# A change to a kernel

A Trainium2 kernel in raw Bass for eight cores. Each change is traced through the code before it is run; then its result is given, and at the end why.

## The inputs

From the reference program:

~~~python
D_MODEL = 2048
BATCH = 4
SEQ = 2048
DEPTH = 1
DEC_BATCH = 4
DEC_SEQ = 8192
N_MEM = 256
D_MIX = D_MODEL
EPS = 1e-6
SSD_WIDTH = D_MIX // 2
SSD_HEAD_DIM = 64
SSD_HEADS = SSD_WIDTH // SSD_HEAD_DIM
SSD_GROUPS = 2
SSD_STATE = 128
SSD_CHUNK = 128
D_CONV = 5
CONV_CH = SSD_WIDTH + 2 * SSD_GROUPS * SSD_STATE
DT_MIN = 1e-3
DT_MAX = 1e-1
ATT_WIDTH = D_MIX // 4
ATT_HEAD_DIM = 64
ATT_HEADS = ATT_WIDTH // ATT_HEAD_DIM
ATT_KV_HEADS = 2
WINDOW = 128
BLOCK = 128
MEM_WIDTH = D_MIX - SSD_WIDTH - ATT_WIDTH
MEM_HEADS = 4
MEM_HEAD_DIM = MEM_WIDTH // MEM_HEADS
IN_SIZES = (CONV_CH, SSD_WIDTH, 2 * SSD_HEADS,
            ATT_HEADS * ATT_HEAD_DIM, ATT_KV_HEADS * ATT_HEAD_DIM, ATT_KV_HEADS * ATT_HEAD_DIM, ATT_WIDTH,
            MEM_WIDTH, MEM_WIDTH)
D_IN = sum(IN_SIZES)
def setup_inputs(seed: int = 0) -> dict:
    key = jax.random.key(seed)
    ks = jax.random.split(key, 24)
    f32 = jnp.float32
    def nrm(k, shape, scale):
        return jax.random.normal(k, shape, f32) * scale
    u = jax.random.uniform(ks[8], (DEPTH, 2, SSD_HEADS), f32)
    dt0 = jnp.exp(u * (math.log(DT_MAX) - math.log(DT_MIN)) + math.log(DT_MIN))
    return {
        'x_prompt': nrm(ks[0], (BATCH, SEQ, D_MODEL), 1.0),
        'x_sample': nrm(ks[1], (DEC_BATCH, DEC_SEQ, D_MODEL), 1.0),
        'mem_prompt': nrm(ks[2], (BATCH, N_MEM, D_MODEL), 1.0),
        'mem_sample': nrm(ks[3], (DEC_BATCH, N_MEM, D_MODEL), 1.0),
        'norm_g': 1.0 + nrm(ks[4], (DEPTH, D_MODEL), 0.02),
        'w_in': nrm(ks[5], (DEPTH, D_MODEL, D_IN), D_MODEL ** -0.5),
        'conv_w': nrm(ks[6], (DEPTH, D_CONV, CONV_CH), D_CONV ** -0.5),
        'conv_b': nrm(ks[7], (DEPTH, CONV_CH), 0.02),
        'dt_bias': dt0 + jnp.log(-jnp.expm1(-dt0)),
        'a_log': jnp.log(jax.random.uniform(ks[9], (DEPTH, 2, SSD_HEADS), f32, minval=1.0, maxval=16.0)),
        'd_skip': 1.0 + nrm(ks[10], (DEPTH, SSD_HEADS), 0.02),
        'ssd_norm_g': 1.0 + nrm(ks[11], (DEPTH, SSD_WIDTH), 0.02),
        'q_norm_g': 1.0 + nrm(ks[12], (DEPTH, ATT_HEAD_DIM), 0.02),
        'k_norm_g': 1.0 + nrm(ks[13], (DEPTH, ATT_HEAD_DIM), 0.02),
        'sink': nrm(ks[14], (DEPTH, ATT_HEADS), 0.5),
        'mem_norm_g': 1.0 + nrm(ks[15], (DEPTH, D_MODEL), 0.02),
        'w_mem_kv': nrm(ks[16], (DEPTH, D_MODEL, 2 * MEM_WIDTH), D_MODEL ** -0.5),
        'mq_norm_g': 1.0 + nrm(ks[17], (DEPTH, MEM_HEAD_DIM), 0.02),
        'mk_norm_g': 1.0 + nrm(ks[18], (DEPTH, MEM_HEAD_DIM), 0.02),
        'w_out': nrm(ks[19], (DEPTH, D_MIX, D_MODEL), D_MIX ** -0.5),
    }
~~~

## The kernel

This version passes the check below. Parts that the changes do not touch are left out, as marked.

~~~python
import numpy as np
from contextlib import ExitStack
import concourse.bass as bass
import concourse.mybir as mybir
from concourse.bass_utils import run_bass_kernel_spmd
F32 = mybir.dt.float32
BF16 = mybir.dt.bfloat16
AF = mybir.ActivationFunctionType
ALU = mybir.AluOpType
AX = mybir.AxisListType
D = 2048
KC = 16
NMEM = 256
EPS = 1e-6
XF, XB, XW, XS, BT, BC, SB, REC = 0, 1024, 2048, 3072, 4096, 4352, 4864, 5888
# ... lines 16 to 27 left out
class Sig:
# ... lines 29 to 38 left out
    def at(self, *event):
        if self.counting:
            return self.sem, self.value.get(event, 0)
        return self.sem, self.value[event]
    def all(self):
        return self.sem, max(self.value.values(), default=0)
# ... lines 45 to 57 left out
    def matmul(self, *a, **k):
        return self
# ... lines 60 to 69 left out
    def tensor_copy(self, *a, **k):
        return self
    def tensor_scalar_mul(self, *a, **k):
        return self
# ... lines 74 to 79 left out
    def memset(self, *a, **k):
        return self
    def dma_start(self, *a, **k):
        return self
    def wait_ge(self, *a, **k):
        return self
    def then_inc(self, *a, **k):
        return self
def build_program(segs):
# ... lines 89 to 94 left out
    def din(name, shape, dt=F32):
        return nc.dram_tensor(name, list(shape), dt, kind="ExternalInput").ap()
    xs = [din(f"x{i}", [T, D]) for i, (T, H) in enumerate(segs)]
    mems = [din(f"mem{i}", [NMEM, D]) for i in range(nseg)]
    w_feat = din("w_feat", [12, 128, KC, 128])
    w_big = din("w_big", [HALVES, 128, 4096])
    w_dt = din("w_dt", [128, KC, 32])
    g_norm = din("g_norm", [128, KC])
    g_ssd = din("g_ssd", [128, 8])
    g_mem = din("g_mem", [128, KC])
    convw_d = din("convw", [128, 12, 5])
    convb_d = din("convb", [128, 12])
    dtb_d = din("dtb", [1, 32])
    alog_d = din("alog", [1, 32])
    dskip_d = din("dskip", [1, 16])
    gq_d = din("gq", [1, 64])
    gk_d = din("gk", [1, 64])
    sink_d = din("sink", [1, 8])
# ... lines 113 to 119 stand in the diff
    ck_st = nc.dram_tensor("ck_st", [n_own, 128, REC], BF16, kind="Internal").ap()
    dt_st = nc.dram_tensor("dt_st", [n_own, 128, 96], F32, kind="Internal").ap()
    with ExitStack() as es:
        def sb(name, shape, dt, stack=es):
            return stack.enter_context(nc.sbuf_tensor(name, list(shape), dt))
        def ps(name, shape, dt):
            return es.enter_context(nc.psum_tensor(name, list(shape), dt))
        sigs = []
        def sig(name, by=1):
            s = Sig(es.enter_context(nc.semaphore(name)), by)
            sigs.append(s)
            return s
        def bank(name):
            s = Bank(es.enter_context(nc.semaphore(name)))
            sigs.append(s)
# ... lines 135 to 162 left out
            cum = sb("cum", [128, 4, 32], F32, sweep_a)
            tot = sb("tot", [128, 4, 32], F32, sweep_a)
            dend = sb("dend", [128, 4, 32], F32, sweep_a)
            onesf = cmat_f[:, 0, :]
            gk_bc = cum[:].rearrange("p c n -> p (c n)")[:, 0:64]
            wdt_f = bg_in[:, 0, 0:512].rearrange("p (k n) -> p k n", n=32)
            wdt = sb("wdt", [128, KC, 32], BF16, sweep_a)
            gn = sb("gn", [128, KC], F32, sweep_a)
            gs = sb("gs", [128, KC], F32, sweep_a)
            gm = sb("gm", [128, KC], F32, sweep_a)
            convw = sb("convw_s", [128, 12, 5], F32, sweep_a)
            convb = sb("convb_s", [128, 12], F32, sweep_a)
        wring = sb("wring", [128, 4, 4096], BF16)
        hnB = sb("hnB", [128, 4, KC, 128], BF16)
        zs = sb("zs", [128, 6, D], BF16)
# ... lines 178 to 184 stand in the diff
        dts = sb("dts", [128, 2, 96], F32)
        X = sb("X", [128, 2, 16, 128], BF16)
        E = sb("E", [128, 16, 128], BF16)
        PT = sb("PT", [128, 2, 3, 512], BF16)
        PmT = sb("PmT", [128, 2, 512], BF16)
        CBm = sb("CBm", [128, 2, 2, 128], BF16)
        yo = sb("yo", [128, 512], F32)
        yg = sb("yg", [128, 1024], F32)
        oall = sb("oall", [128, D], BF16)
        S = sb("S", [128, 1024], F32)
        Sbf = sb("Sbf", [128, 1024], BF16)
# ... lines 196 to 202 stand in the diff
        gmq_bc = sb("gmq_bc", [128, 128], F32)
        ssn = sb("ssn", [128, 2, 8], F32)
        rstdn = sb("rstdn", [128, 2, 8], F32)
        den = sb("den", [128, 4, 4], F32)
        ss2 = sb("ss2", [128, 2], F32)
        rs2 = sb("rs2", [128, 2], F32)
        psA = [ps(f"psA{i}", [128, 512], F32) for i in range(4)]
        psT = ps("psT", [128, 2048], BF16)
        psY = ps("psY", [128, 1024], F32)
        pv = psT[:].rearrange("p (k n) -> p k n", n=128)
        identb = cmat_b[:, 0, :]
        Tf_f, Tb_f = cmat_f[:, 1, :], cmat_f[:, 2, :]
        Tf_b, Tb_b = cmat_b[:, 1, :], cmat_b[:, 2, :]
        Lf_b, Lb_b = cmat_b[:, 3, :], cmat_b[:, 4, :]
        def bc(ap, shape, axis):
# ... lines 218 to 233 left out
        d_alibi = sig("d_alibi", 16)
# ... lines 235 to 252 left out
        p_s = sig("p_s")
# ... lines 254 to 271 left out
        v_par = sig("v_par")
# ... lines 273 to 291 left out
        g_par = sig("g_par")
# ... lines 293 to 296 left out
        AT = [(si, ti) for si in range(nseg) for ti in range(segs[si][0] // 512 - 1, -1, -1)]
        def blocks_of(p):
            si, ti = AT[p]
# ... lines 300 to 307 left out
        for p_ in range(len(AT)):
# ... lines 309 to 314 left out
        for si_, ti_ in AT:
# ... lines 316 to 330 left out
        for si_, ti_ in AT:
# ... lines 332 to 353 left out
        def slot_a(j):
            if j < n_feat:
                si, ti, cb = feat_of[j]
                return AT.index((si, ti)), si, ti, cb
            return len(AT), None, None, j - n_feat
        def dtk(p):
            return AT[p]
        BTL = [(si, ti) for si in range(nseg) for ti in range(own_tiles[si])]
        CH = [(si, ch) for si in range(nseg) for ch in range(own[si])]
        ob_of = {k: n for n, k in enumerate(CH)}
        def keys_of(si, ch):
            NB = segs[si][0] // 128
            return [kb for kb in (ch - 1, ch, ch + 1) if 0 <= kb < NB]
        def kv_no(si, blk):
            return own_base[si] + si + blk
# ... lines 369 to 376 left out
            kvs += nxt
            out += [[(("kv", 0),) + k] for k in kvs]
            out += [[(("q", 0),) + k] for k in nxt]
            if t >= 1:
                out += [[(("o", i),) + k] for i in range(4) for k in blocks_b(t - 1)]
            out += [[(("mq", 0),) + k] for k in nxt]
            out += [[(("z", i),) + k] for i in range(4) for k in nxt]
            return out
        STEPS = ("s0", "s1", "otr", "s2", "s3", "s4", "s5", "s6", "s7", "s8", "s9")
        plan_b = []
        waiting = [[], []]
        def put_slot(units, steps):
            transposes = waiting.pop(0)
            waiting.append([unit for unit in units if unit[0][0] in ("kv", "q", "mq", "mk")])
            for unit in units:
# ... lines 392 to 400 stand in the diff
                put_slot([((kind_, 0), si_, mb_)], [])
        for slot_ in dense_of(-1):
            put_slot(slot_, [])
        put_slot([], [])
        put_slot([], [])
        plan_b.append(("x0",))
        for t_ in range(len(BTL)):
            slots_ = dense_of(t_)
            keys_ = blocks_b(t_)
            for c_ in range(4):
                ob_ = ob_of[keys_[c_]]
                mine_ = slots_[len(slots_) * c_ // 4:len(slots_) * (c_ + 1) // 4]
                steps_ = [(s_, ob_ - 1 if s_ == "otr" else ob_) for s_ in STEPS if s_ != "otr" or ob_]
                if not mine_:
                    put_slot([], steps_)
# ... lines 416 to 418 left out
        plan_b += [("on", len(CH) - 1), ("otr", len(CH) - 1)]
# ... lines 420 to 423 left out
        for stage_ in plan_b:
# ... lines 425 to 436 left out
            if stage_[0] == "ntr":
# ... lines 438 to 447 left out
        for ob_, (si_, ch_) in enumerate(CH):
            kbs_ = keys_of(si_, ch_)
            uses_ = [("cb",)] + [("s", 0, kb) for kb in kbs_[:2]] + [("s", 0, kb) for kb in kbs_[2:]] + [("s", 1, kb) for kb in kbs_]
# ... lines 451 to 487 left out
        def sp_setup(e):
# ... lines 489 to 494 left out
            e.wait_ge(*g_par.at("gs"))
# ... lines 496 to 511 left out
            e.wait_ge(*v_par.at("wdt"))
            sp_bg_in(e, 0)
            sp_bg_in(e, 1)
        def sp_hn(e, n):
            si, b = norm_of[n]
            if b <= own[si]:
                e.wait_ge(*T[0].at("hn", n))
                e.wait_ge(*T[1].at("hn", n))
                e.dma_start(out=hn_st[kv_no(si, b)], in_=hnT[:, norm_slot(n)]).then_inc(*d_hnst[norm_slot(n)](n))
        def sp_chunk(e, kind, si, ch):
            n = chunk_no[si, ch]
            if kind == "tr" and ch < own[si]:
                ob, c, p = ob_of[si, ch], ch % 4, AT.index((si, ch // 4))
                e.wait_ge(*A[2 + conv_no[si, ch // 4, 11] % 2].at("cv", si, ch // 4, 11))
# ... lines 526 to 532 left out
            if kind == "st" and ch <= own[si]:
                e.wait_ge(*a_Sa.at(n))
                e.dma_start(out=ck_st[ob_of[si, ch - 1], :, SB:REC], in_=Sa_bf[:]).then_inc(*d_sb(n))
        def sp_sweep_a(e):
            sp_setup(e)
            for j in range(n_slots):
                p, si, ti, cb = slot_a(j)
                if j < n_feat and p + 1 < len(AT):
# ... lines 541 to 552 left out
        def pe_norm(e, n):
            e.wait_ge(*a_hn.at(n))
            for h in range(2):
                e.wait_ge(*T[h].free_for("hn", n))
                for k in range(8 * h, 8 * h + 8):
                    ins = e.transpose(out=pv[:, k, :], in_=hn[:, k * 128:(k + 1) * 128], identity=identb)
                ins.then_inc(*p_hnT(n, h))
        def pe_feat(e, j):
# ... lines 561 to 570 left out
            for k in range(KC):
                ins = e.matmul(psA[j % 2][:, 0:n * 128].rearrange("p (s n) -> p s n", n=128), lhsT=wf[:, cb, k, :], rhs=hnT[:, s0:s0 + n, k, :],
                               start=k == 0, stop=k == KC - 1)
            ins.then_inc(*p_feat(j))
        def pe_conv(e, si, ti, cb):
# ... lines 576 to 581 left out
            for k in range(5):
                ins = e.matmul(psA[2 + n % 2][:], lhsT=Dw[:, cb, k, :], rhs=u[:, j % 15, k:k + 512], start=k == 0, stop=k == 4)
            ins.then_inc(*p_conv(si, ti, cb))
        def pe_dt(e, p):
            e.wait_ge(*Y[1].free_for("dt", p))
            if p == 0:
                e.wait_ge(*v_par.at("wdt"))
            pd = psY[:, 512:640].rearrange("p (c n) -> p c n", n=32)
            for i in range(4):
                for k in range(KC):
                    ins = e.matmul(pd[:, i, :], lhsT=hnT[:, p % 2 * 4 + i, k, :], rhs=wdt[:, k, :], start=k == 0, stop=k == KC - 1)
            ins.then_inc(*p_dt(p))
        def cum_psum():
            return [psY[:, c:c + 128].rearrange("p (c n) -> p c n", n=32) for c in (512, 640)]
        def pe_cum(e, p):
            e.wait_ge(*v_dt.at("a4", p))
            e.wait_ge(*Y[1].free_for("cum", p))
            if p == 0:
                e.wait_ge(*g_par.at("ones"))
# ... lines 601 to 605 left out
        def pe_chunk_a(e, kind, si, ch):
            n, p, c = chunk_no[si, ch], AT.index((si, ch // 4)), ch % 4
            if kind == "tr":
                e.wait_ge(*A[2 + conv_no[si, ch // 4, 9] % 2].at("cv", si, ch // 4, 9))
                for h, cbs, use in ((0, range(8), "x"), (1, range(8, 10), "bt")):
                    e.wait_ge(*T[h].free_for(use, n))
                    for cb in cbs:
                        ins = e.transpose(out=psT[:, cb * 128:(cb + 1) * 128], in_=cv[:, p % 2, cb, c * 128:(c + 1) * 128], identity=identb)
                    ins.then_inc(*p_ctr(n, h))
            else:
                e.wait_ge(*v_xw.at(n))
                e.wait_ge(*T[1].at("bt", n))
                for g in range(2):
                    e.wait_ge(*Y[g].free_for("S", n))
                    e.matmul(psY[:, g * 512:(g + 1) * 512], lhsT=rec_a[:, n % 2, BT + g * 128:BT + (g + 1) * 128],
                             rhs=xw[:, g * 512:(g + 1) * 512], start=True, stop=True).then_inc(*p_sta(n, g))
        def pe_sweep_a(e):
            e.wait_ge(*v_par.at("cmat"))
            for n in range(4):
                pe_norm(e, n)
            for j in range(n_slots):
                p, si, ti, cb = slot_a(j)
                if j < n_feat:
                    pe_feat(e, j)
                for key in convs_of.get(j, []):
# ... lines 631 to 637 stand in the diff
                for step in chunk_steps.get(j, []):
                    pe_chunk_a(e, *step)
        def act_norm_sq(e, n):
            e.wait_ge(*d_x[n % 2].at(n))
            if n >= 1:
                e.wait_ge(*p_hnT.at(n - 1, 1))
            if n >= 2:
                e.wait_ge(*g_rx.at(n - 2))
            e.activation(out=hn[:], in_=xin[:, n % 2, :], func=AF.Square, accum_out=ssx[:, n % 2:n % 2 + 1]).then_inc(*a_sq(n))
        def act_norm_apply(e, n):
            e.wait_ge(*g_rx.at(n))
            e.activation(out=hn[:], in_=xin[:, n % 2, :], func=AF.Identity, scale=rstdx[:, n % 2:n % 2 + 1]).then_inc(*a_hn(n))
        def act_norm_out(e, n):
            e.wait_ge(*p_hnT.at(n, 1))
            hn_slot_free(e, n)
# ... lines 653 to 667 left out
        def act_conv(e, si, ti, cb):
            n, p = conv_no[si, ti, cb], AT.index((si, ti))
# ... lines 670 to 675 left out
        def stored(p):
            return AT[p][1] < own_tiles[AT[p][0]]
        def last_chunk(p):
            return chunk_no[AT[p][0], 4 * AT[p][1]]
# ... lines 680 to 686 left out
        def act_exps(e, p):
            if p < len(AT):
# ... lines 689 to 700 left out
        def act_chunk_a(e, kind, si, ch):
            n = chunk_no[si, ch]
# ... lines 703 to 712 left out
            elif ch <= own[si]:
# ... lines 714 to 717 left out
        def act_sweep_a(e):
# ... lines 719 to 725 left out
            for j in range(n_slots):
                p, si, ti, cb = slot_a(j)
                ahead = j < n_feat and p + 1 < len(AT)
# ... lines 729 to 738 left out
                if cb == 9 and p < len(AT) or cb == 1 and p == len(AT):
# ... lines 740 to 749 left out
        def dve_Dw(e, cb):
            for k in range(5):
                ins = e.tensor_scalar_mul(out=Dw[:, cb, k, :], in0=cmat_f[:, 0, :], scalar1=convw[:, cb, k:k + 1])
            if cb == 11:
                ins.then_inc(*v_Dw())
# ... lines 755 to 770 left out
        def dve_dts(e, p):
            if p < len(AT):
# ... lines 773 to 785 left out
        def dve_chunk_a(e, kind, si, ch):
            n, p, c = chunk_no[si, ch], AT.index((si, ch // 4)), ch % 4
            if kind == "tr":
# ... lines 789 to 796 left out
                if ch:
# ... lines 798 to 800 left out
                if ch < own[si]:
# ... lines 802 to 807 left out
            else:
                opening = ch == segs[si][0] // 128 - 1
# ... lines 810 to 818 left out
                for g in range(2):
                    gs_ = slice(g * 512, (g + 1) * 512)
# ... lines 821 to 825 left out
        def dve_sweep_a(e):
            e.wait_ge(*d_const.all())
            e.tensor_copy(out=cmat_b[:, 0:3, :], in_=cmat_f[:])
            e.tensor_copy(out=cmat_b[:, 3:5, :], in_=bg_in[:, 1, 0:256].rearrange("p (a n) -> p a n", n=128)).then_inc(*v_par("cmat"))
            e.tensor_tensor(out=wdt[:], in0=wdt_f, in1=bc(gn[:], [128, KC, 32], 2), op=ALU.mult).then_inc(*v_par("wdt"))
            for n in range(4):
                dve_wf(e, n)
                dve_norm_out(e, n)
            e.wait_ge(*a_par.at("sink"))
            e.tensor_scalar_mul(out=A_bc[:], in0=A_bc[:], scalar1=-1.0).then_inc(*v_par("A"))
            e.tensor_scalar_mul(out=esink[:], in0=esink[:], scalar1=2.0)
            e.tensor_tensor(out=gq_bc[:], in0=gq_bc[:], in1=gk_bc, op=ALU.mult).then_inc(*v_par("gains"))
            e.wait_ge(*v_par.at("gains"))
            for j in range(n_slots):
                p, si, ti, cb = slot_a(j)
                if p == 0 and cb < 8:
                    dve_wf(e, cb + 4)
                if j < 12:
                    dve_Dw(e, j)
                if j < n_feat and p + 1 < len(AT) and cb in (1, 3, 5, 7):
# ... lines 846 to 852 stand in the diff
                if cb == 8 and p < len(AT):
                    dve_dt(e, p)
                for step in chunk_steps.get(j, []):
                    dve_chunk_a(e, *step)
                for q in prep_of.get(j, []):
                    dve_bg(e, q)
        def pool_norm(e, n):
            r = rstdx[:, n % 2:n % 2 + 1]
            e.wait_ge(*a_sq.at(n))
            if n >= 2:
                e.wait_ge(*a_hn.at(n - 2))
            e.tensor_scalar(out=r, in0=ssx[:, n % 2:n % 2 + 1], scalar1=1.0 / D, scalar2=EPS, op0=ALU.mult, op1=ALU.add).then_inc(*g_rx("mean", n))
            e.wait_ge(*g_rx.at("mean", n))
            e.tensor_tensor(out=r, in0=r, in1=mhalf[:, 0:1], op=ALU.pow).then_inc(*g_rx(n))
        def pool_u(e, j):
# ... lines 868 to 880 left out
        def pool_sweep_a(e):
            e.memset(mhalf[:], -0.5).then_inc(*g_par("mhalf"))
            e.memset(gs[:], 1.0).then_inc(*g_par("gs"))
            e.wait_ge(*g_par.at("gs"))
            for n in range(4):
                pool_norm(e, n)
            for j in range(n_slots):
                p, si, ti, cb = slot_a(j)
                if j == 12:
                    e.wait_ge(*v_Dw.at())
                    e.memset(onesf, 1.0).then_inc(*g_par("ones"))
                if j < n_feat and p + 1 < len(AT) and cb in (0, 2, 4, 6):
                    pool_norm(e, 4 * p + 4 + cb // 2)
                if j < n_feat:
                    pool_u(e, j)
        def unit_psum(u):
            b = unit_no[u] % 2
            return Y[b], psY[:, b * 512:(b + 1) * 512]
        def unit_ob(u):
# ... lines 900 to 905 stand in the diff
            return rec[:, m % 2, 0:4096].bitcast(F32)
        def ntr_psum(u):
            b = ntr_no[u] % 2
            return T[b], psT[:, b * 1024:b * 1024 + 512]
        def score_split(ob):
            si, ch = CH[ob]
            uses = [(g, kb) for g in range(2) for kb in keys_of(si, ch)]
            return (uses[:2], uses[2:5], uses[5:]) if len(uses) == 6 else (uses[:2], uses[2:], [])
        def opening(ob):
            return CH[ob][1] == 0
        def closing(ob):
            return CH[ob][1] == own[CH[ob][0]] - 1
        def acc(ob, *use):
            return A[acc_of[(ob,) + use]], psA[acc_of[(ob,) + use]]
        def last_reader(n):
            for si in range(nseg):
                if n <= kv_no(si, own[si]):
                    return ob_of[si, min(n - kv_no(si, 0) + 1, own[si] - 1)]
# ... lines 924 to 933 left out
        def sp_hn_back(e, ob):
            si, blk = CH[ob]
            e.dma_start(out=hnB[:, ob % 4], in_=hn_st[kv_no(si, blk)]).then_inc(*d_hn[ob % 4](ob))
        def sp_hn_beyond(e, si):
            e.dma_start(out=hnL[:], in_=hn_st[kv_no(si, own[si])]).then_inc(*d_hn[4](si))
        def sp_rec(e, ob):
            if ob < len(CH):
# ... lines 941 to 943 left out
                    if not opening(ob - 2):
                        e.wait_ge(*v_S.at("mul", ob - 2))
                e.dma_start(out=dts[:, ob % 2, :], in_=dt_st[ob]).then_inc(*d_ck[ob % 2]("steps", ob))
                e.dma_start(out=rec[:, ob % 2, :], in_=ck_st[ob]).then_inc(*d_ck[ob % 2](ob))
        def sp_res(e, n):
            (kind, i), si, blk = res_of[n]
            if n >= 4:
                e.wait_ge(*d_y[n % 4].at(n - 4))
            e.dma_start(out=res[:, n % 4, :], in_=xs[si][blk * 128:(blk + 1) * 128, i * 512:(i + 1) * 512]).then_inc(*d_res[n % 4](n))
        def sp_sweep_b(e):
            e.wait_ge(*p_feat.at(n_feat - 1))
            for s in d_bgout + d_hnst:
                e.wait_ge(*s.all())
            sp_group(e, 0)
            sp_group(e, 1)
# ... lines 959 to 965 stand in the diff
                if m >= 2:
                    e.wait_ge(*a_hn.at("m", m - 2))
                e.dma_start(out=xm(m), in_=mems[si][mb * 128:(mb + 1) * 128, :]).then_inc(*d_xm[m % 2](m))
            sp_hn_beyond(e, 0)
            for ob in range(2):
                e.wait_ge(*a_hn.at("m", len(MEMB) - 2 + ob))
                sp_rec(e, ob)
            for stage in plan_b:
                if stage[0] == "unit":
                    u = stage[1]
                    g = group_no[u]
                    if u == group_first[g] and g:
                        sp_group(e, g + 1)
                    for n, key in res_of.items():
                        if unit_no[key] == unit_no[u] + 2:
# ... lines 981 to 991 left out
        def pe_unit(e, u):
# ... lines 993 to 1014 left out
            for k in range(KC):
                if kind == "kv":
                    ins = e.matmul(psum[:, 0:256], lhsT=src[:, k, :], rhs=wring[:, halves[0] % 4, k * 256:(k + 1) * 256], start=k == 0, stop=k == KC - 1)
                else:
                    ins = e.matmul(psum, lhsT=src[:, k, :], rhs=wring[:, halves[k // 8] % 4, k % 8 * 512:(k % 8 + 1) * 512], start=k == 0, stop=k == KC - 1)
            ins.then_inc(*p_unit(u))
        def pe_ntr(e, u):
            n = norm_unit[u]
            e.wait_ge(*(v_qn.at(n) if u[0][0] in ("kv", "mk") else unit_psum(u)[0].at("unit", u)))
            Tb, psum = ntr_psum(u)
            e.wait_ge(*Tb.free_for("ntr", u))
            for i in range(1 if u[0][0] == "kv" else 4):
                ins = e.transpose(out=psum[:, i * 128:(i + 1) * 128], in_=qn[:, n % 2, i * 128:(i + 1) * 128], identity=identb)
            ins.then_inc(*p_ntr(u))
        def pe_memory(e, m):
            e.wait_ge(*a_hn.at("m", m))
            for h in range(2):
                e.wait_ge(*T[h].free_for("hn", "m", m))
                for k in range(8 * h, 8 * h + 8):
                    ins = e.transpose(out=pv[:, k, :], in_=oall[:, k * 128:(k + 1) * 128], identity=identb)
                ins.then_inc(*p_hnT("m", m, h))
        def pe_scores(e, ob, uses):
            si, ch = CH[ob]
            for g, kb in uses:
# ... lines 1039 to 1047 stand in the diff
                e.wait_ge(*v_X.at(ob, d, hq // 2))
            e.wait_ge(*Ab.free_for("E", ob, hq))
            e.matmul(psum[:].rearrange("p (h n) -> p h n", n=128), lhsT=Lf_b, rhs=X[:, 0, 4 * hq:4 * hq + 4, :], start=True, stop=False)
            e.matmul(psum[:].rearrange("p (h n) -> p h n", n=128), lhsT=Lb_b, rhs=X[:, 1, 4 * hq:4 * hq + 4, :], start=False, stop=True).then_inc(*p_seg(ob, hq))
        def pe_pv(e, ob, g):
            si, ch = CH[ob]
            kbs = keys_of(si, ch)
            Ab, psum = acc(ob, "pv", g)
            e.wait_ge(*acc(ob, "s", g, kbs[-1])[0].at("PT", ob, g, kbs[-1]))
            e.wait_ge(*Ab.free_for("o", ob, g))
            po = psum[:, 0:260].rearrange("p (h n) -> p h n", n=65)
            for r in range(4):
                for n, kb in enumerate(kbs):
                    ins = e.matmul(po[:, r, :], lhsT=PT[:, g, kb - ch + 1, r * 128:(r + 1) * 128], rhs=vaug[:, kv_no(si, kb) % 12, g, :],
                                   start=n == 0, stop=n == len(kbs) - 1)
            ins.then_inc(*p_pv(ob, g))
        def pe_ms(e, ob, mc):
            si, ch = CH[ob]
            Ab, psum = acc(ob, "ms", mc)
            e.wait_ge(*ntr_psum((("mq", 0), si, ch))[0].at("ntr", (("mq", 0), si, ch)))
            e.wait_ge(*Ab.free_for("Pm", ob, mc))
            for h in range(4):
                ins = e.matmul(psum[:, h * 128:(h + 1) * 128], lhsT=mkT[:, si, h, mc * 128:(mc + 1) * 128], rhs=mqT[:, ob % 6, h * 128:(h + 1) * 128],
                               start=True, stop=True)
            ins.then_inc(*p_ms(ob, mc))
        def pe_mpv(e, ob, hp):
            si, ch = CH[ob]
# ... lines 1075 to 1078 left out
            for hh in range(2):
                for mc in range(2):
                    h = 2 * hp + hh
                    ins = e.matmul(po[:, hh, :], lhsT=PmT[:, mc, h * 128:(h + 1) * 128], rhs=mvaug[:, si, mc, h, :], start=mc == 0, stop=mc == 1)
            ins.then_inc(*p_mpv(ob, hp))
        def pe_y(e, ob, g):
# ... lines 1085 to 1088 left out
            e.matmul(psum[:], lhsT=identb, rhs=r[:, XS + g * 512:XS + (g + 1) * 512], start=True, stop=False)
            for h in range(8 * g, 8 * g + 8):
                out = psum[:, (h - 8 * g) * 64:(h - 8 * g + 1) * 64]
                e.matmul(out, lhsT=E[:, h, :], rhs=r[:, XF + h * 64:XF + (h + 1) * 64], start=False, stop=False)
                ins = e.matmul(out, lhsT=X[:, 1, h, :], rhs=r[:, XB + h * 64:XB + (h + 1) * 64], start=False, stop=h == 8 * g + 7)
            ins.then_inc(*p_y(ob, g))
# ... lines 1095 to 1109 left out
        def pe_otr(e, ob):
            e.wait_ge(*a_o.at(ob))
            e.wait_ge(*acc(ob, "mpv", 1)[0].at("mo", ob, 1))
            for h in range(2):
                e.wait_ge(*T[h].free_for("o", ob))
                for k in range(8 * h, 8 * h + 8):
                    ins = e.transpose(out=pv[:, k, :], in_=oall[:, k * 128:(k + 1) * 128], identity=identb)
                ins.then_inc(*p_otr(ob, h))
        def pe_step(e, step, ob):
            r = rec[:, ob % 2]
            if step == "s0":
# ... lines 1121 to 1123 left out
                for g in range(2):
                    ins = e.matmul(psum[:, g * 128:(g + 1) * 128], lhsT=r[:, BC + g * 128:BC + (g + 1) * 128],
                                   rhs=r[:, BC + (2 + g) * 128:BC + (3 + g) * 128], start=True, stop=True)
                ins.then_inc(*p_cb(ob))
                q = ("q", 0), CH[ob][0], CH[ob][1]
                e.wait_ge(*ntr_psum(q)[0].at("ntr", q))
# ... lines 1130 to 1160 left out
        def pe_sweep_b(e):
            e.wait_ge(*g_par.at("aug"))
            e.wait_ge(*v_par.at("alibi"))
            for m in range(len(MEMB)):
                pe_memory(e, m)
            for stage in plan_b:
                if stage[0] == "unit":
                    pe_unit(e, stage[1])
                elif stage[0] == "ntr":
                    pe_ntr(e, stage[1])
                elif stage[0] == "x0":
                    for si, mb in MEMB:
                        e.wait_ge(*ntr_psum((("mk", 0), si, mb))[0].at("ntr", (("mk", 0), si, mb)))
# ... lines 1174 to 1192 left out
        def act_unit(e, u):
# ... lines 1194 to 1203 left out
            else:
                n = norm_unit[u]
                sq_free(e, u)
                if kind == "kv":
                    e.activation(out=sq[:, 0:128], in_=psum[:, 0:128], func=AF.Square, scale=64 ** -0.5).then_inc(*a_usq(n))
                    if kv_no(si, blk) >= 12:
                        e.wait_ge(*p_pv.at(last_reader(kv_no(si, blk) - 12), 1))
                    e.activation(out=vaug[:, kv_no(si, blk) % 12, :, 0:64], in_=psum[:, 128:256].rearrange("p (g d) -> p g d", d=64), func=AF.Copy).then_inc(*a_v(u))
                else:
                    e.activation(out=sq[:], in_=psum, func=AF.Square, scale=head_shape(u)[1] ** -0.5).then_inc(*a_usq(n))
        def act_scores(e, ob, uses):
            si, ch = CH[ob]
            for g, kb in uses:
                Ab, psum = acc(ob, "s", g, kb)
                e.wait_ge(*p_s.at(ob, g, kb))
                if ob:
                    e.wait_ge(*p_pv.at(ob - 1, g))
                e.activation(out=PT[:, g, kb - ch + 1, :], in_=psum[:], func=AF.Exp, scale=0.125).then_inc(*Ab("PT", ob, g, kb))
# ... lines 1222 to 1233 left out
        def act_on(e, ob):
# ... lines 1235 to 1237 left out
            for g in range(2):
                gs_ = slice(g * 512, (g + 1) * 512)
                ins = e.activation(out=oall[:, gs_], in_=yg[:, gs_], func=AF.Identity, scale=rs2[:, g:g + 1])
            ins.then_inc(*a_o(ob))
# ... lines 1242 to 1276 left out
        def act_sweep_b(e):
# ... lines 1278 to 1280 left out
            for stage in plan_b:
# ... lines 1282 to 1289 left out
        def dve_unit(e, u):
            (kind, i), si, blk = u
            Yb, psum = unit_psum(u)
            if kind == "z":
# ... lines 1294 to 1297 left out
                e.scalar_tensor_tensor(out=zs[:, ob % 6, i * 512:(i + 1) * 512], in0=sq[:], scalar=1.0, in1=psum, op0=ALU.add, op1=ALU.mult).then_inc(*Yb("unit", u))
# ... lines 1299 to 1326 left out
                e.tensor_tensor(out=out, in0=p3, in1=by, op=ALU.mult).then_inc(*Yb("unit", u))
                return
            mid, gain = (kt, gq_bc) if kind == "kv" else (yo, gmq_bc)
            m3 = mid[:, 0:nh * hd].rearrange("p (h d) -> p h d", d=hd)
            if n and norm_unit_of[n - 1][0][0] == kind:
                e.wait_ge(*v_qn.at(n - 1))
            e.tensor_tensor(out=m3, in0=p3, in1=by, op=ALU.mult).then_inc(*Yb("unit", u))
            e.wait_ge(*Yb.at("unit", u))
            e.tensor_tensor(out=out, in0=m3, in1=bc(gain[:], [128, nh, hd], 1), op=ALU.mult).then_inc(*v_qn(n))
        def dve_ntr(e, u):
            (kind, i), si, blk = u
            Tb, psum = ntr_psum(u)
            e.wait_ge(*p_ntr.at(u))
            if kind == "mk":
                e.tensor_copy(out=mkT[:, si, :, blk * 128:(blk + 1) * 128], in_=psum.rearrange("p (h n) -> p h n", n=128)).then_inc(*Tb("ntr", u))
            elif kind == "kv":
# ... lines 1343 to 1349 stand in the diff
                if old >= 0:
                    e.wait_ge(*(p_pv.at(old, 1) if kind == "q" else p_ms.at(old, 1)))
                e.tensor_copy(out=qT[:, ob % 8, :] if kind == "q" else mqT[:, ob % 6, :], in_=psum).then_inc(*Tb("ntr", u))
        def dve_X(e, ob, d, half):
            if ob >= len(CH):
                return
            e.wait_ge(*d_ck[ob % 2].at(ob))
            if ob:
                e.wait_ge(*(p_y.at(ob - 1, 1) if d else p_seg.at(ob - 1, 3)))
            h0 = 8 * half
            e.tensor_tensor(out=X[:, d, h0:h0 + 8, :], in0=bc(recf(ob)[:, d * 16 + h0:d * 16 + h0 + 8], [128, 8, 128], 2),
                            in1=bc((Tf_b, Tb_b)[d], [128, 8, 128], 1), op=ALU.mult).then_inc(*v_X(ob, d, half))
        def dve_M(e, ob, hq):
            hs = slice(4 * hq, 4 * hq + 4)
            e.wait_ge(*acc(ob, "seg", hq)[0].at("E", ob, hq))
            e.wait_ge(*acc(ob, "cb")[0].at("CB", ob))
# ... lines 1366 to 1368 left out
        def dve_pv(e, ob, g):
# ... lines 1370 to 1379 left out
            for r in range(4):
                c0 = 1024 + (4 * g + r) * 64
                ins = e.scalar_tensor_tensor(out=oall[:, c0:c0 + 64], in0=po[:, r, 0:64], scalar=dn[:, r:r + 1], in1=zs[:, ob % 6, c0:c0 + 64],
                                             op0=ALU.mult, op1=ALU.mult)
            ins.then_inc(*Ab("o", ob, g))
        def dve_mpv(e, ob, hp):
# ... lines 1386 to 1391 left out
            for hh in range(2):
                c0 = 1536 + (2 * hp + hh) * 128
                ins = e.scalar_tensor_tensor(out=oall[:, c0:c0 + 128], in0=po[:, hh, 0:128], scalar=dn[:, hh:hh + 1], in1=zs[:, ob % 6, c0:c0 + 128],
                                             op0=ALU.mult, op1=ALU.mult)
            ins.then_inc(*Ab("mo", ob, hp))
# ... lines 1397 to 1410 left out
        def dve_gate(e, ob, g):
            gs_ = slice(g * 512, (g + 1) * 512)
# ... lines 1413 to 1419 left out
            e.tensor_tensor(out=yg[:, gs_], in0=yo[:], in1=zs[:, ob % 6, gs_], op=ALU.mult).then_inc(*v_y("g", ob, g))
        def dve_step(e, step, ob):
# ... lines 1422 to 1461 left out
                dve_gate(e, ob, 1)
            elif step == "s9":
                if not opening(ob):
                    e.wait_ge(*v_S.at("mul", ob))
                elif ob:
                    e.wait_ge(*acc(ob - 1, "st", 1)[0].at("S", ob - 1, 1))
                for g in range(2):
                    Ab, psum = acc(ob, "st", g)
                    gs_ = slice(g * 512, (g + 1) * 512)
                    e.wait_ge(*p_st.at(ob, g))
                    if opening(ob):
                        e.tensor_copy(out=S[:, gs_], in_=psum[:]).then_inc(*Ab("S", ob, g))
                    else:
                        e.tensor_tensor(out=S[:, gs_], in0=S[:, gs_], in1=psum[:], op=ALU.add).then_inc(*Ab("S", ob, g))
                dve_X(e, ob + 1, 1, 1)
# ... lines 1477 to 1483 stand in the diff
                e.wait_ge(*p_hnT.at("m", m, 0))
                e.tensor_copy(out=oT[:, m, 0:8, :], in_=pv[:, 0:8, :]).then_inc(*T[0]("hn", "m", m))
            e.wait_ge(*v_par.at("memory gains"))
            for stage in plan_b:
                if stage[0] == "unit":
                    dve_unit(e, stage[1])
                elif stage[0] == "scale":
                    dve_scale(e, stage[1])
                elif stage[0] == "ntr":
                    dve_ntr(e, stage[1])
                elif stage[0] == "x0":
                    for d in range(2):
                        for half in range(2):
                            dve_X(e, 0, d, half)
                elif stage[0] in STEPS:
# ... lines 1499 to 1506 left out
            e.tensor_tensor(out=r, in0=r, in1=mhalf[:, 0:1], op=ALU.pow).then_inc(*g_rx("m", m))
        def pool_unit(e, u):
            (kind, i), si, blk = u
            if kind == "o":
                n = res_no[u]
                e.wait_ge(*unit_psum(u)[0].at("unit", u))
                e.dma_start(out=ys[si][blk * 128:(blk + 1) * 128, i * 512:(i + 1) * 512], in_=res[:, n % 4, :]).then_inc(*d_y[n % 4](n))
            elif u in norm_unit:
                n = norm_unit[u]
                nh, hd = head_shape(u)
                r = rstdn[:, n % 2, 0:nh]
                e.wait_ge(*v_ms.at(n))
                if n >= 2:
                    before = norm_unit_of[n - 2]
                    e.wait_ge(*unit_psum(before)[0].at("unit", before))
# ... lines 1522 to 1528 stand in the diff
            for stage in plan_b:
                if stage[0] == "unit":
                    pool_unit(e, stage[1])
                elif stage[0] == "s9":
                    ob = stage[1]
                    e.wait_ge(*a_y2.at(ob, 1))
                    if ob:
                        e.wait_ge(*a_o.at(ob - 1))
                    e.tensor_scalar(out=rs2[:], in0=ss2[:], scalar1=4 * EPS, scalar2=0.0, op0=ALU.add, op1=ALU.add).then_inc(*g_y("mean", ob))
                    e.wait_ge(*g_y.at("mean", ob))
                    e.tensor_tensor(out=rs2[:], in0=rs2[:], in1=mhalf[:, 0:2], op=ALU.pow).then_inc(*g_y(ob))
        def sp_program(e):
            sp_sweep_a(e)
            sp_sweep_b(e)
        def pe_program(e):
# ... lines 1544 to 1555 left out
        for program in programs:
            program(Counting())
        for s in sigs:
            s.again()
        block = es.enter_context(nc.Block())
        block.sync(sp_program)
        block.tensor(pe_program)
        block.scalar(act_program)
        block.vector(dve_program)
        block.gpsimd(pool_program)
    return nc
def _consts():
    i = np.arange(128)
    ident = np.eye(128, dtype=np.float32)
    Tf = (i[:, None] <= i[None, :]).astype(np.float32)
    Tb = (i[:, None] >= i[None, :]).astype(np.float32)
# ... lines 1572 to 1588 stand in the diff
def _halves(W):
    r = _rows(W)
    return [np.ascontiguousarray(r[:, 8 * h:8 * h + 8, c:c + 512]).reshape(128, 4096) for c in range(0, W.shape[1], 512) for h in range(2)]
def _core_params(p, rev):
    w_in = p["w_in"]
    xbc, zssd, dtc, q, k, v, zatt, mq, zmem = np.split(w_in, np.cumsum([1536, 1024, 32, 512, 128, 128, 512, 512])[:], axis=1)
    dt_f, dt_b = dtc[:, 0:16], dtc[:, 16:32]
    dtb = p["dt_bias"].reshape(2, 16)
    alog = p["a_log"].reshape(2, 16)
    convw = p["conv_w"]
    if rev:
        dt_f, dt_b = dt_b, dt_f
        dtb = dtb[::-1]
        alog = alog[::-1]
        convw = convw[::-1]
    q = q.reshape(D, 2, 4, 64).transpose(0, 2, 1, 3).reshape(D, 512)
    kv = np.ascontiguousarray(_rows(np.concatenate([k, v], axis=1))).reshape(128, 4096)
    big = [kv] + _halves(np.concatenate([q, mq, zssd, zatt, zmem], axis=1)) + _halves(p["w_out"]) + _halves(p["w_mem_kv"])
    cmat, al = _consts()
    f = np.float32
    out = {
        "w_feat": np.ascontiguousarray(_rows(xbc).reshape(128, KC, 12, 128).transpose(2, 0, 1, 3)),
        "w_big": np.stack(big),
        "w_dt": np.ascontiguousarray(np.concatenate([dt_f, dt_b], 1).reshape(KC, 128, 32).transpose(1, 0, 2)),
        "g_norm": np.ascontiguousarray(p["norm_g"].reshape(KC, 128).T),
        "g_ssd": np.ascontiguousarray(p["ssd_norm_g"].reshape(8, 128).T),
        "g_mem": np.ascontiguousarray(p["mem_norm_g"].reshape(KC, 128).T),
        "convw": np.ascontiguousarray(convw.reshape(5, 12, 128).transpose(2, 1, 0)),
        "convb": np.ascontiguousarray(p["conv_b"].reshape(12, 128).T),
        "dtb": np.ascontiguousarray(dtb.reshape(1, 32)),
        "alog": np.ascontiguousarray(alog.reshape(1, 32)),
# ... lines 1620 to 1626 left out
        "alibi": al,
    }
    return {k_: np.ascontiguousarray(v_, dtype=f) for k_, v_ in out.items()}
_PARAM_NAMES = ("norm_g", "w_in", "conv_w", "conv_b", "dt_bias", "a_log", "d_skip", "ssd_norm_g", "q_norm_g",
                "k_norm_g", "sink", "mem_norm_g", "w_mem_kv", "mq_norm_g", "mk_norm_g", "w_out")
def run_layer(seq_groups, params, n_pairs):
    p0 = {k: np.asarray(params[k], np.float32)[0] for k in _PARAM_NAMES}
# ... lines 1634 to 1637 left out
    for c in range(2 * n_pairs):
        kk, par = c // 2, c % 2
        m = dict(cp[par])
        for i, (x, mem) in enumerate(seq_groups):
            xx = np.asarray(x[kk], np.float32)
            m[f"x{i}"] = np.ascontiguousarray(xx[::-1] if par else xx)
            m[f"mem{i}"] = np.ascontiguousarray(np.asarray(mem[kk], np.float32))
# ... lines 1645 to 1647 left out
    for i, (x, mem) in enumerate(seq_groups):
        T = x.shape[1]
        H = T // 2
        y = np.empty((n_pairs, T, D), np.float32)
# ... lines 1652 to 1660 left out
def kernel(x_prompt, x_sample, mem_prompt, mem_sample, **params):
    outs = run_layer([(np.asarray(x_sample), np.asarray(mem_sample)), (np.asarray(x_prompt), np.asarray(mem_prompt))],
                     params, 4)
    return (outs[1], outs[0])
~~~

## The check

Each version is built for the chip and then run in the instruction-level simulator with its race detector on. The run must end, and the outputs must be finite and agree with the reference within bounds. A version can fail by a data race, a semaphore race, a deadlock, NaN or inf, wrong values, a read of memory that it has not written, or a refusal by the build. The simulator fills memory that was never written with NaN and refuses most reads of bytes that still belong to an earlier tile.

## Change 1, to the kernel above

~~~diff
--- before.py
+++ after.py
@@ -113,7 +113,7 @@
     gmq_d = din("gmq", [1, 128])
     gmk_d = din("gmk", [1, 128])
     cmat_d = din("cmat", [128, 5, 128])
-    alibi_d = din("alibi", [128, 6, 512])
+    alibi_d = din("alibi", [128, 3, 512])
     ys = [nc.dram_tensor(f"y{i}", [H, D], F32, kind="ExternalOutput").ap() for i, (T, H) in enumerate(segs)]
     wb = nc.dram_tensor("wb", [HALVES, 128, 4096], BF16, kind="Internal").ap()
     hn_st = nc.dram_tensor("hn_st", [n_own + nseg, 128, KC, 128], BF16, kind="Internal").ap()
@@ -178,7 +178,7 @@
         hnL = sb("hnL", [128, KC, 128], BF16)
         qT = sb("qT", [128, 8, 512], BF16)
         mqT = sb("mqT", [128, 6, 512], BF16)
-        kT = sb("kT", [128, 12, 128], BF16)
+        kT = sb("kT", [128, 12, 2, 128], BF16)
         vaug = sb("vaug", [128, 12, 2, 65], BF16)
         oT = sb("oT", [128, 5, KC, 128], BF16)
         rec = sb("rec", [128, 2, REC], BF16)
@@ -196,7 +196,8 @@
         res = sb("res", [128, 4, 512], F32)
         mkT = sb("mkT", [128, 2, 4, NMEM], BF16)
         mvaug = sb("mvaug", [128, 2, 2, 4, 129], BF16)
-        alibi_b = sb("alibi_b", [128, 6, 512], BF16)
+        alibi_b = sb("alibi_b", [128, 3, 512], BF16)
+        ident16 = sb("ident16", [128, 128], BF16)
         sq = sb("sq", [128, 512], F32)
         qn = sb("qn", [128, 2, 512], BF16)
         kt = sb("kt", [128, 128], F32)
@@ -392,9 +393,9 @@
                 plan_b.append(("unit", unit))
             for unit in transposes:
                 plan_b.append(("ntr", unit))
+            plan_b.extend(steps)
             for unit in waiting[1]:
                 plan_b.append(("scale", unit))
-            plan_b.extend(steps)
         MEMB = [(si, mb) for si in range(nseg) for mb in range(2)]
         for kind_ in ("mk", "mv"):
             for si_, mb_ in MEMB:
@@ -631,7 +632,7 @@
                     pe_conv(e, *key)
                 if j < n_feat and p + 1 < len(AT) and cb in (1, 3, 5, 7):
                     pe_norm(e, 4 * p + 4 + cb // 2)
-                if cb == 7 and p < len(AT) and p or cb == 1 and p == len(AT):
+                if cb == 2 and p < len(AT) and p or cb == 1 and p == len(AT):
                     pe_cum(e, p - 1)
                 if cb == 8 and p < len(AT):
                     pe_dt(e, p)
@@ -846,7 +847,7 @@
                     dve_norm_out(e, 4 * p + 4 + cb // 2)
                 if cb == 0 and p:
                     dve_dts(e, p - 1)
-                if cb == 7 and p < len(AT) and p or cb == 1 and p == len(AT):
+                if cb == 2 and p < len(AT) and p or cb == 1 and p == len(AT):
                     dve_cum(e, p - 1)
                 if cb == 2 and p == len(AT):
                     dve_dts(e, p)
@@ -900,6 +901,7 @@
             return ob_of[u[1], u[2]]
         def oT_of(ob):
             return hnB[:, ob % 4] if ob >= len(CH) - 4 else oT[:, ob % 5]
+        slopes = (identb, ident16[:])
         def recf(ob):
             return dts[:, ob % 2, :]
         def xm(m):
@@ -959,7 +961,7 @@
             for ob in range(4):
                 sp_hn_back(e, ob)
             wait_sweep_a(e)
-            e.dma_start(out=zs[:].rearrange("p a n -> p (a n)")[:, 0:6144].bitcast(F32).rearrange("p (a n) -> p a n", n=512), in_=alibi_d).then_inc(*d_alibi())
+            e.dma_start(out=zs[:].rearrange("p a n -> p (a n)")[:, 0:3072].bitcast(F32).rearrange("p (a n) -> p a n", n=512), in_=alibi_d).then_inc(*d_alibi())
             e.dma_start(out=gmq_bc[:], in_=gmq_d.partition_broadcast(128)).then_inc(*d_gm("q"))
             e.dma_start(out=kt[:], in_=gmk_d.partition_broadcast(128)).then_inc(*d_gm("k"))
             for m, (si, mb) in enumerate(MEMB):
@@ -1039,9 +1041,8 @@
                 Ab, psum = acc(ob, "s", g, kb)
                 e.wait_ge(*ntr_psum(kv_unit(si, kb))[0].at("ntr", kv_unit(si, kb)))
                 e.wait_ge(*Ab.free_for("PT", ob, g, kb))
-                ks = slice(g * 64, (g + 1) * 64)
-                e.matmul(psum[:], lhsT=kT[ks, kv_no(si, kb) % 12, :], rhs=qT[ks, ob % 8, :], start=True, stop=False)
-                e.matmul(psum[:], lhsT=identb, rhs=alibi_b[:, (kb - ch + 1) * 2 + g, :], start=False, stop=True).then_inc(*p_s(ob, g, kb))
+                e.matmul(psum[:], lhsT=kT[:, kv_no(si, kb) % 12, g, :], rhs=qT[:, ob % 8, :], start=True, stop=False)
+                e.matmul(psum[:], lhsT=slopes[g], rhs=alibi_b[:, kb - ch + 1, :], start=False, stop=True).then_inc(*p_s(ob, g, kb))
         def pe_seg(e, ob, hq):
             Ab, psum = acc(ob, "seg", hq)
             for d in range(2):
@@ -1343,7 +1344,10 @@
                 n = kv_no(si, blk)
                 if n >= 12:
                     e.wait_ge(*p_pv.at(last_reader(n - 12), 1))
-                e.tensor_copy(out=kT[:, n % 12, :], in_=psum[:, 0:128]).then_inc(*Tb("ntr", u))
+                for g in range(2):
+                    ks = slice(g * 64, (g + 1) * 64)
+                    ins = e.tensor_copy(out=kT[ks, n % 12, g, :], in_=psum[ks, 0:128])
+                ins.then_inc(*Tb("ntr", u))
             else:
                 ob = unit_ob(u)
                 old = ob - (8 if kind == "q" else 6)
@@ -1477,7 +1481,8 @@
         def dve_sweep_b(e):
             wait_sweep_a(e)
             e.wait_ge(*d_alibi.at())
-            e.tensor_copy(out=alibi_b[:], in_=zs[:].rearrange("p a n -> p (a n)")[:, 0:6144].bitcast(F32).rearrange("p (a n) -> p a n", n=512)).then_inc(*v_par("alibi"))
+            e.tensor_scalar_mul(out=ident16[:], in0=identb, scalar1=0.0625)
+            e.tensor_copy(out=alibi_b[:], in_=zs[:].rearrange("p a n -> p (a n)")[:, 0:3072].bitcast(F32).rearrange("p (a n) -> p a n", n=512)).then_inc(*v_par("alibi"))
             e.wait_ge(*d_gm.all())
             e.tensor_tensor(out=gmq_bc[:], in0=gmq_bc[:], in1=kt[:], op=ALU.mult).then_inc(*v_par("memory gains"))
             for m in range(len(MEMB)):
@@ -1522,7 +1527,12 @@
                 e.tensor_tensor(out=r, in0=ssn[:, n % 2, 0:nh], in1=mhalf[:, 0:nh], op=ALU.pow).then_inc(*g_rs(n))
         def pool_sweep_b(e):
             wait_sweep_a(e)
-            e.memset(vaug[:, :, :, 64:65], 2.0)
+            e.memset(vaug[:, :, :, 64:65], 2.0).then_inc(*g_par("values"))
+            e.wait_ge(*g_par.at("values"))
+            e.memset(kT[0:64, :, 1, :], 0.0).then_inc(*g_par("keys 0"))
+            e.wait_ge(*g_par.at("keys 0"))
+            e.memset(kT[64:128, :, 0, :], 0.0).then_inc(*g_par("keys 1"))
+            e.wait_ge(*g_par.at("keys 1"))
             e.memset(mvaug[:, :, :, :, 128:129], 2.0).then_inc(*g_par("aug"))
             for m in range(len(MEMB)):
                 pool_memory(e, m)
@@ -1572,17 +1582,13 @@
     Lf = (i[:, None] > i[None, :]).astype(np.float32)
     Lb = (i[:, None] < i[None, :]).astype(np.float32)
     cmat = np.ascontiguousarray(np.stack([ident, Tf, Tb, Lf, Lb], 1))
-    al = np.zeros((128, 6, 512), np.float32)
+    al = np.zeros((128, 3, 512), np.float32)
     s_ = i[:, None]
     t_ = i[None, :]
     for o in range(3):
         dist = np.abs(t_ - s_ - 128 * (o - 1)).astype(np.float32)
-        for g in range(2):
-            for r in range(4):
-                h = 4 * g + r
-                slope = 2.0 ** (-(h + 1))
-                v = np.where(dist <= 128, -8.0 * slope * dist, -240000.0)
-                al[:, o * 2 + g, r * 128:(r + 1) * 128] = v
+        for r in range(4):
+            al[:, o, r * 128:(r + 1) * 128] = np.where(dist <= 128, -8.0 * 2.0 ** (-(r + 1)) * dist, -3840000.0)
     return cmat, al
 def _rows(W):
     return W.reshape(KC, 128, W.shape[1]).transpose(1, 0, 2)
~~~

### Trace

1. Hunks in order.
- `alibi_d`: 6 to 3 planes.
- `kT`: a group axis of 2 is added.
- `alibi_b`: 3 planes; new `ident16`.
- `put_slot`: `plan_b.extend(steps)` now precedes the "scale" stages.
- `pe_cum`, `dve_cum`: slot cb 7 becomes cb 2. Bank `Y[1]`, buffers `cum`, `tot`.
- `slopes`: new tuple.
- SP: alibi staging in `zs` is halved.
- `pe_scores`: K is 128 rather than 64; the bias goes through `slopes[g]`.
- `dve_ntr`: two half-partition copies into `kT`.
- `dve_sweep_b`: writes `ident16`.
- `pool_sweep_b`: two `kT` memsets, three new `g_par` events.
- `_consts`: 3 planes, mask -3840000.

2. Bias arithmetic. Head h = 4g + r had slope 2^-(4g+r+1). The plane holds 2^-(r+1), and g = 1 multiplies by 0.0625 = 2^-4, giving 2^-(r+5), which is the old value. Distances to 128 times powers of two fit bf16 exactly. The mask becomes about -3840000 for g = 0 and -240000 for g = 1; times 0.125 both drive Exp to 0. Old plane `(kb - ch + 1) * 2 + g` becomes `kb - ch + 1`, in 0..2, against 3 planes. Columns stay `r * 128`. Values agree.

3. Staging size. `zs` viewed as bf16 columns 0:3072 and bitcast to F32 gives 1536 = 3 × 512, the same on the SP write and the DVE read. DVE waits `d_alibi.at()` before the copy. The DRAM shape [128, 3, 512] matches `al`.

4. Does the PE see `ident16` complete? `tensor_scalar_mul(out=ident16[:]...)` carries no increment; the following alibi copy increments `v_par("alibi")`, and `pe_sweep_b` waits for it before any stage. VectorE is a strict FIFO in the Trainium skill's VectorE and TensorE queue descriptions, and its DRAIN passage adds that the next op does not start until the pipe empties. The increment on the later copy therefore stands behind the earlier write. The input `identb` is `cmat_b[:, 0, :]`, written at the head of `dve_sweep_a` before `v_par("cmat")`; DVE later waits on `v_par.at("gains")`, a higher count of the same semaphore, so that read is not stale. The memset to `onesf` touches `cmat_f`, not `cmat_b`. The operand is bf16 SBUF with one tensor input and an immediate: legal.

5. `kT` contents. For g = 0 the lhsT is `kT[:, slot, 0, :]`: partitions 0:64 come from the DVE copy with `ks = 0:64`, partitions 64:128 from Pool's `kT[64:128, :, 0, :]` memset. For g = 1 the halves swap: DVE writes 64:128, Pool zeroes 0:64. Every contracted row is written. `qT[:, ob % 8, :]` is filled on all 128 partitions by its copy, so zero rows meet finite numbers. q is packed as (r, g, 64), so after transposition partition g*64+d holds group g, agreeing with `ks`.

6. Can a memset erase a key? Pool covers (0:64, plane 1) and (64:128, plane 0); DVE covers (0:64, plane 0) and (64:128, plane 1). No byte is shared, so no order is needed. The zero planes are never rewritten: slot n % 12 reuse touches only the key halves.

7. PE against the memsets. `g_par` rises by "values", "keys 0", "keys 1", "aug", each of the first three waited on by Pool before the next instruction. `pe_sweep_b` begins with `e.wait_ge(*g_par.at("aug"))`, the last of them, so both memsets have landed. `Sig.at` looks up the counted value, so the numbers move together. The waits also remove the Q7 ordering question. GpSimd writes SBUF only.

8. Reuse of a key slot. For n >= 12 DVE waits `p_pv.at(last_reader(n - 12), 1)` before both copies. The pv of a block follows its score matmuls on the PE, which complete in program order. Only the second copy increments `Tb`; DVE FIFO covers the first. Reads are from a single PSUM operand, bf16, at partition starts 0 and 64. Legal.

9. Space. `kT` gains 3072 bytes, `alibi_b` loses 3072, `ident16` adds 256. The printed sweep-B buffers, `wring` through `rs2`, add to: 32768 + 16384 + 24576 + 4096 + 8192 + 6144 + 6144 + 3120 + 20480 + 23552 = 145456; `dts` to `Sbf` 38656, making 184112; `res`, `mkT`, `mvaug`, `alibi_b`, `ident16`, `sq`, `qn`, `kt`, `gmq_bc`, small ones 25072, making 209184. The usable size is about 212992. Persistent buffers are in lines left out; `cmat_b` is at least 1280. About 3800 bytes remain for them, where 4064 did before. This is not closable from the print; a small risk of refusal remains.

10. Moved addresses. Buffers between `kT` and `alibi_b` shift. What SP fills before `wait_sweep_a` is `wring` (presumably through `sp_group`) and `hnB`, both allocated before `kT`, so neither moves. Pool and DVE call `wait_sweep_a` first.

11. Scale after steps. Could a step need the current slot's scale? Transposes popped in a slot belong to units two slots earlier, and "ntr" still precedes the steps. s0 waits for the q transpose, which that older scale feeds. PE's next use of the same Y bank is two units on; dense slots print one unit each, and by then DVE has only steps whose PE halves lie earlier on the PE queue. Pool's `g_rs` comes from "unit", ahead of the steps. No cycle appears.

12. Shared `yo`. `dve_scale` writes it as `mid` and `dve_gate` also uses it. Before, DVE alternated scale, steps, scale; after, steps, scale, steps. Scale writes `yo` only for the mk units, all before the first step, and each after the first waits `v_qn.at(n - 1)` before its write; the read after write inside scale waits `Yb.at("unit", u)`. Order of `Yb` and `v_qn` events among units is unchanged.

13. cum at cb 2. Slot p = 1, cb 2 is j = 12. `dve_dts(e, 0)` runs at cb 0, j = 10, ahead of it; at the tail, cum at cb 1 likewise follows dts at cb 0. Pool's "ones" memset is at j = 12 after `v_Dw` (DVE j = 11), and `pe_cum` for p = 0 waits `g_par.at("ones")`. PE and DVE moved alike, and dt at cb 8 still comes after cum(p - 1). `gk_bc` lies on `cum` but is read before the first slot.

14. Does an earlier cum overwrite a live `cum` or `tot`, or disagree with a recorded order for `Y[1]`? `dve_cum`, `act_exps`, `dve_chunk_a`'s reads and `Bank.free_for` are left out. Printed lines put `dve_dts(p - 1)` at cb 0 before the new cum, so values due there are taken first; chunk steps reading `tot` later would be harmed, and nothing printed shows this. The point stays open without a finding.

15. Weighing. The riskiest new access is PE's full-height `kT` read; it closes on `g_par.at("aug")` with the `Tb("ntr", u)` wait. Left over are the unprinted cum consumers and bank order (wrong values or deadlock), then the space margin. No printed line fails, so the forecast is a pass with moderate confidence.

Verdict before the run: it passes the check (chance of passing: 70 in 100).

### Result

The version passed the check. It also gave the right result on a Trainium2 chip.

## Why change 1 passed

A near version failed with a data race:

~~~text
RaceCondition: Serialization hazard (Pool instruction with Q7 core 4 writing SBUF partitions 64-79 then Pool instruction with Q7 core 0 writing SBUF partitions 64-79): the earlier instruction is Pool instruction #608 and engine Pool is only synchronized with Pool instructions through #607 when the current instruction issues; two Q7 cores both reading, or both writing, the same 16 SBUF partitions at the same time can corrupt data and hang the Pool engine (seen on trn2 hardware). Make the Pool engine wait for the earlier instruction's completion before it issues the current one.
Earlier instruction:
[cut]
~~~

From that version to this one:

~~~diff
--- before.py
+++ after.py
@@ -1528,7 +1528,10 @@
         def pool_sweep_b(e):
             wait_sweep_a(e)
-            e.memset(vaug[:, :, :, 64:65], 2.0)
-            e.memset(kT[0:64, :, 1, :], 0.0)
-            e.memset(kT[64:128, :, 0, :], 0.0)
+            e.memset(vaug[:, :, :, 64:65], 2.0).then_inc(*g_par("values"))
+            e.wait_ge(*g_par.at("values"))
+            e.memset(kT[0:64, :, 1, :], 0.0).then_inc(*g_par("keys 0"))
+            e.wait_ge(*g_par.at("keys 0"))
+            e.memset(kT[64:128, :, 0, :], 0.0).then_inc(*g_par("keys 1"))
+            e.wait_ge(*g_par.at("keys 1"))
             e.memset(mvaug[:, :, :, :, 128:129], 2.0).then_inc(*g_par("aug"))
             for m in range(len(MEMB)):
~~~

The easiest place to break was `pool_sweep_b`. By the rule settled for this case, Q7 cores are counted from the operand's start partition. `vaug[:, :, :, 64:65]` starts at 0, so core 4 writes partitions 64-79. `kT[64:128, :, 0, :]` starts at 64, so core 0 writes that same group. The Trainium skill's GPSIMD page says consecutive Pool instructions are not a barrier between cores. The message adds that two cores writing the same 16 partitions at the same time can corrupt data and hang the engine; `vaug` and `kT` share no byte, so the fault is not an overlap of data.

The near version issued these memsets with no wait. Its message, core 4 then core 0 on partitions 64-79, fits that pair: of the memsets in the diff only `kT[64:128, :, 0, :]` puts core 0 on partitions 64-79, and `kT[0:64, :, 1, :]` reaches no partition above 63. Here `e.wait_ge(*g_par.at("values"))` makes the `vaug` memset finish first. `e.wait_ge(*g_par.at("keys 1"))` covers the reverse step, from the start-64 memset to the start-0 `mvaug` memset; no run of a version lacking only that wait is shown.

The older kernel needed neither wait: `vaug` and `mvaug` both start at 0, so each core kept its own partitions. The PE is held by `g_par.at("aug")`, so it reads finished zeros.

The trace in hindsight. The forecast was right. Step 7 decided it, but only with "The waits also remove the Q7 ordering question"; it did not name the start-0 and start-64 memsets, and step 15 ranked the PE read as riskiest instead.

Step 4 overstates "the next op does not start until the pipe empties": the VectorE page adds that an op which is not held starts earlier, and these two SBUF ops both start at partition 0. The order of `ident16` before the increment rests on the strict FIFO.

The byte totals in step 9 recount correctly: 209184, leaving 3808. Step 10 is incomplete: the buffers after `ident16`, from `sq` on, also move, by its 256 bytes, though the conclusion about `wring` and `hnB` stands. Steps 9, 10, 11 and 14 rested on left-out lines. The pass settles the space doubt and, for this run, the cum placement and the moved scale.

To carry over. When a change adds Pool writes that start at a partition other than 0, compare which Q7 core writes each 16-partition group in them and in the Pool instructions around them, and have a completion wait or an explicit drain where two different cores both write a group, even if no byte is shared.
